# A change to a kernel

A Trainium2 kernel in Tile. Each change is traced through the code before it is run; then its result is given, and at the end why.

## The inputs

From the reference program:

~~~python
D_MODEL = 1024
BATCH = 1
SEQ = 512
DEPTH = 1
F32 = jnp.float32
CHUNK = 64
N_BRANCH = 4
BRANCH_WIDTH = D_MODEL
EPS = 1e-6
SSM_HEAD_DIM = 64
SSM_HEADS = BRANCH_WIDTH // SSM_HEAD_DIM
SSM_GROUPS = 4
SSM_STATE = 128
SSM_CONV = 4
SSM_XBC = BRANCH_WIDTH + 2 * SSM_GROUPS * SSM_STATE
LRU_BLOCKS = 16
LRU_BLOCK = BRANCH_WIDTH // LRU_BLOCKS
LRU_CONV = 4
LRU_C = 8.0
RET_HEADS = 8
RET_QK_DIM = 64
RET_V_DIM = BRANCH_WIDTH // RET_HEADS
RET_QK = RET_HEADS * RET_QK_DIM
ROPE_BASE = 10000.0
RWKV_HEAD = 64
RWKV_HEADS = BRANCH_WIDTH // RWKV_HEAD
RWKV_W_LORA = 64
RWKV_A_LORA = 64
RWKV_G_LORA = 128
RWKV_IN = 3 * BRANCH_WIDTH + RWKV_W_LORA + RWKV_A_LORA + RWKV_G_LORA
RWKV_LN_EPS = 64e-5
D_FF = 256 * ((8 * D_MODEL // 3 + 255) // 256)
FFN_CONV = 3
IN_SPLITS = (BRANCH_WIDTH, SSM_XBC, SSM_HEADS,
             BRANCH_WIDTH, BRANCH_WIDTH,
             RET_QK, RET_QK, BRANCH_WIDTH, BRANCH_WIDTH,
             RWKV_IN,
             N_BRANCH * D_MODEL)
def setup_inputs(seed=0):
    out = dict(first_inputs(seed))
    for name, value in second_inputs(seed + 1).items():
        if name != "x":
            out[name + "_2"] = value
    return out
def setup_inputs(seed=0):
    import zlib
    import numpy as np
    out = dict(_drawn_inputs(seed))
    spreads = {}
    factors = {'mix_norm_2': 8.0,
     'w_in_2': 5.684,
     'a_cmp_pos_k_2': 8.0,
     'a_cmp_w1_k_2': 8.0,
     'a_cmp_w2_k_2': 8.0,
     'a_cmp_pos_v_2': 8.0,
     'a_cmp_w1_v_2': 8.0,
     'a_cmp_w2_v_2': 8.0,
     'b_sinks_2': 64.0,
     'c_q_norm_2': 8.0,
     'c_w_q_up_2': 8.0,
     'c_kv_norm_2': 8.0,
     'c_w_kv_up_2': 8.0,
     'w_branch_gate_2': 8.0,
     'w_branch_a_2': 7.421,
     'w_branch_b_2': 8.0,
     'w_branch_c_2': 8.0,
     'w_out_2': 5.061,
     'ffn_norm_2': 52.82,
     'ple_norm_2': 64.0,
     'w_ple_gate_2': 39.464,
     'p_2': 8.0,
     'w_ple_proj_2': 8.0}
    for name, (base, spread) in spreads.items():
        noise = np.random.default_rng([zlib.crc32(name.encode()), seed]).standard_normal(out[name].shape)
        drawn = base * np.exp(spread * noise) if base else spread * noise
        out[name] = __import__('jax').numpy.asarray(drawn.astype(out[name].dtype))
    for name, factor in factors.items():
        out[name] = (out[name] * factor).astype(out[name].dtype)
    return out
~~~

## The kernel

This version passes the check below. Parts that the changes do not touch are left out, as marked.

~~~python
import itertools
import math
from contextlib import ExitStack
import concourse.bass as bass
import concourse.tile as tile
from concourse import mybir
from concourse.masks import make_identity
from concourse._compat import with_exitstack
F32 = mybir.dt.float32
F32R = mybir.dt.float32r
I32 = mybir.dt.int32
AF = mybir.ActivationFunctionType
ALU = mybir.AluOpType
AX = mybir.AxisListType
PSUM = bass.MemoryType.PSUM
DRAM = bass.MemoryType.DRAM
P = 128
S = 512
D = 1024
KC = D // P
EPS = 1e-6
FF1 = 2816
NFF = FF1 // P
# ... lines 24 to 29 stand in the diff
GC = math.sqrt(2.0 / math.pi)
def _param_layout():
    sizes = [
        ("norm_mix", 8), ("ssm_conv_w", 64), ("ssm_conv_b", 16), ("ssm_norm", 8), ("ssm_d", 8),
        ("lru_conv_w", 32), ("lru_conv_b", 8), ("lru_b_a", 8), ("lru_b_i", 8), ("lru_lam", 8),
        ("ret_norm", 8), ("rwkv_mu", 26), ("rwkv_w0", 8), ("rwkv_a0", 8), ("rwkv_k_k", 8),
        ("rwkv_k_a", 8), ("rwkv_r_k", 8), ("rwkv_ln_w", 8), ("rwkv_ln_b", 8), ("norm_ffn", 8),
        ("ffn_conv_w", 132), ("ffn_conv_b", 44), ("norm_final", 8),
        ("mix_norm_2", 16), ("ffn_norm_2", 16), ("ple_norm_2", 16), ("c_q_norm_2", 4),
# ... lines 39 to 59 left out
class Unit:
    def __init__(self, b, pool, T, n, sc, keys, mask, mw, v, out, gate=None, sink=None, add=False, done=None):
        self.__dict__.update(locals())
    def scores(self):
        b, n = self.b, self.n
        pt = b.psum()
        for lo, hi, prods in self.keys:
            for i, (q, k) in enumerate(prods):
# ... lines 68 to 70 left out
    def softmax(self):
# ... lines 72 to 74 left out
        mx, sm = b.t2("a2", T), b.t2("a2", T)
        nc.vector.tensor_reduce(mx, s, axis=AX.X, op=ALU.max)
        if self.sink is None:
            b.ts(mx, mx, -self.sc)
        else:
            b.ts(mx, mx, self.sc)
            b.tt(mx, mx, self.sink, ALU.max)
            es = b.t2("a2", T)
# ... lines 83 to 85 left out
        self.P = b.pt_(self.pool, "P")
# ... lines 87 to 89 left out
        if self.sink is not None:
            b.add(sm, sm, es)
        nc.vector.reciprocal(sm, sm)
        if self.gate is not None:
            b.mul(sm, sm, self.gate)
        self.coef = sm
    def transposes(self):
        b, w = self.b, self.T * self.n
        pt = b.psum()
# ... lines 99 to 101 left out
        b.act(self.PT[:, :w], pt[:, :w], AF.Copy)
    def values(self):
        b, T = self.b, self.T
        po = b.plt()
        nb = self.n // P
        for t in range(T):
            for k in range(nb):
                b.mm(po[:, 64 * t:64 * t + 64], self.PT[:, (t * nb + k) * P:(t * nb + k + 1) * P], self.v[t][k],
                     start=k == 0, stop=k == nb - 1)
        if self.add:
            for t in range(T):
                b.stt(self.out, po[:, 64 * t:64 * t + 64], self.coef[:, t:t + 1], self.out, ALU.mult, ALU.add)
        else:
            b.mul(self.out.rearrange("p (t d) -> p t d", t=T), po[:, :64 * T].rearrange("p (t d) -> p t d", t=T),
                  self.coef[:, :, None].to_broadcast([P, T, 64]))
        if self.done is not None:
            self.done()
class B:
    def __init__(self, ctx, tc, ap):
# ... lines 121 to 123 left out
        self.wr = e(tc.tile_pool(name="wr", bufs=NWR))
        self.wh = e(tc.tile_pool(name="wh", bufs=3))
        self.tiny = e(tc.tile_pool(name="tiny", bufs=4))
        self.hp = e(tc.tile_pool(name="hp", bufs=1, reuse_waits="tile"))
        self.pj = e(tc.tile_pool(name="pj", bufs=2, space=PSUM))
        self.ps = e(tc.tile_pool(name="ps", bufs=4, space=PSUM))
        self.pl = e(tc.tile_pool(name="pl", bufs=2, space=PSUM))
        self.dr = e(tc.tile_pool(name="dr", bufs=1, space=DRAM))
        self.n = 0
    def name(self, s):
        self.n += 1
        return f"{s}{self.n}"
    def act(self, out, in_, f, bias=0.0, scale=1.0, accum=None):
        if accum is None:
            return self.nc.scalar.activation(out, in_, f, bias=bias, scale=scale)
        return self.nc.scalar.activation(out, in_, f, bias=bias, scale=scale, accum_out=accum)
    def dma(self, out, in_):
        return self.nc.sync.dma_start(out, in_)
    def mm(self, out, lhsT, rhs, start=True, stop=True):
        return self.nc.tensor.matmul(out, lhsT, rhs, start=start, stop=stop)
    def tt(self, out, a, b, op):
        return self.nc.vector.tensor_tensor(out, a, b, op=op)
    def mul(self, out, a, b):
        return self.tt(out, a, b, ALU.mult)
    def add(self, out, a, b):
        return self.tt(out, a, b, ALU.add)
# ... lines 150 to 155 left out
    def stt(self, out, a, s, b, op0=ALU.mult, op1=ALU.mult):
        return self.nc.vector.scalar_tensor_tensor(out, a, s, b, op0=op0, op1=op1)
# ... lines 158 to 160 left out
    def psum(self):
        return self.ps.tile([P, S], F32, tag="ps", name=self.name("ps"))
    def pjt(self):
        return self.pj.tile([P, S], F32, tag="pj", name=self.name("pj"))
    def plt(self):
        return self.pl.tile([P, S], F32, tag="pl", name=self.name("pl"))
    def split(self, hi, lo, src, scale=None):
# ... lines 168 to 174 left out
        raw = self.wr.tile([P, 1024], F32, tag="wr", name=self.name("wr"))
        self.dma(raw[:, :n], src)
        hi = self.wh.tile([P, 1024], F32R, tag="whi", name=self.name("whi"))
        lo = self.wh.tile([P, 1024], F32R, tag="wlo", name=self.name("wlo"), bufs=2)
# ... lines 179 to 181 left out
        (wh, wl), (xh, xl) = ws, xs
        self.mm(out, wh, xh, start=first, stop=False)
        self.mm(out, wh, xl, start=False, stop=False)
        self.mm(out, wl, xh, start=False, stop=last)
    def pmm(self, w, off, x, kc, m=P):
        (hi, lo), (xh, xl) = w, x
        pt = self.pjt()
# ... lines 189 to 192 left out
    def proj(self, src, x, kc=KC, m=P):
        return self.pmm(self.wtile(src, kc * m), 0, x, kc, m)
# ... lines 195 to 199 left out
    def rstd_rows(self, sq, dst, n=D):
        pt = self.psum()
# ... lines 202 to 210 left out
        pr = self.psum()
# ... lines 212 to 217 left out
        self.act(e, ax, AF.Exp, scale=-1.0)
# ... lines 219 to 268 left out
    def first_norm(self):
        self.new_h()
        with self.tc.tile_pool(name="n1", bufs=1, reuse_waits="tile") as pool:
# ... lines 272 to 288 left out
    def rwkv_setup(self, pool):
        nc = self.nc
        self.rk = {}
# ... lines 292 to 295 left out
        self.PC = self.cp1.tile([P, 8, 8], F32, name="PC")
        self.NPC = self.cp1.tile([P, 8, 8], F32, name="NPC")
# ... lines 298 to 317 left out
        self.act(t, ps, AF.Copy, scale=self.dpar["mu1"][:, ch:ch + 1])
# ... lines 319 to 325 left out
        self.act(self.sg, t, AF.Tanh, scale=0.5)
# ... lines 327 to 333 left out
    def rwkv_core(self, pool, p):
# ... lines 335 to 339 left out
        rk = self.rk
# ... lines 341 to 343 left out
        self.act(u, psw, AF.Tanh, bias=self.dpar["w0h"][:, p:p + 1], scale=0.5)
# ... lines 345 to 348 left out
        self.act(Pt, cum, AF.Exp, scale=-CDEC)
        self.act(cum, cum, AF.Exp, scale=CDEC)
# ... lines 351 to 355 left out
        self.act(a, psa, AF.Tanh, bias=self.dpar["a0h"][:, p:p + 1], scale=0.5)
# ... lines 357 to 359 left out
        self.act(sq, k, AF.Square, scale=self.par("rwkv_k_k", p))
# ... lines 361 to 369 left out
        KR = pool.tile([P, 8, 2, 64], F32, tag="KR", name=self.name("KR"), bufs=2)
# ... lines 371 to 375 left out
        self.act(a, a, AF.Identity, scale=self.par("rwkv_k_a", p), bias=self.dpar["ka1"][:, p:p + 1])
# ... lines 377 to 390 left out
        BO = pool.tile([P, 8, 2, 64], F32, tag="BO", name=self.name("BO"))
        KV = pool.tile([P, 8, 64], F32, tag="KV", name=self.name("KV"))
        AR = pool.tile([P, 8, 2, 64], F32, tag="AR", name=self.name("AR"))
        yield
        for hf in range(2):
            bd = self.bd[hf]
            h4 = slice(4 * hf, 4 * hf + 4)
            for src, n in ((kk, "b"), (k, "k")):
                for h in range(2):
                    q = slice(64 * h, 64 * h + 64)
                    self.mul(bd[n][q, :, q], c3(src)[q, h4], c3(cum)[q, h4])
            ps1, ps2 = self.psum(), self.psum()
            for i in range(4):
                nc.tensor.transpose(ps1[:, i * P:(i + 1) * P], bd["b"][:, i], self.ident)
            bN = pool.tile([P, 4, P], F32, tag="bN", name=self.name("bN"), bufs=2)
            self.act(bN.rearrange("p c t -> p (c t)"), ps1, AF.Copy)
            self.dma(rk["bN"][p][:, h4], bN)
# ... lines 408 to 410 left out
            self.act(kN.rearrange("p c t -> p (c t)"), ps2, AF.Copy)
            g1, g2 = self.psum(), self.psum()
            for i in range(4):
                self.mm(g1[:, i * P:(i + 1) * P], bd["b"][:, i],
                        KR[:, 4 * hf + i].rearrange("p a t -> p (a t)"))
            m = self.con["maskb"].rearrange("p (a t) -> p a t", a=2)
            g4 = lambda t: t.rearrange("p (c a t) -> p c a t", c=4, a=2)
            self.mul(AR[:, h4], g4(g1), m[:, None].to_broadcast([P, 4, 2, 64]))
            for i in range(4):
                self.mm(g2[:, i * P:(i + 1) * P], bd["k"][:, i],
                        KR[:, 4 * hf + i].rearrange("p a t -> p (a t)"))
            m = self.con["maskk"].rearrange("p (a t) -> p a t", a=2)
            for h in range(2):
                q = slice(64 * h, 64 * h + 64)
                self.mul(bd["br"][q, :, :, q], g4(g2)[q], m[q, None].to_broadcast([64, 4, 2, 64]))
            yield
            bo, kv = self.psum(), self.psum()
            for i in range(4):
                c = 4 * hf + i
# ... lines 430 to 433 left out
            self.act(BO[:, h4].rearrange("p c a t -> p (c a t)"), bo, AF.Copy)
            self.mul(KV[:, h4], kv[:, :256].rearrange("p (c t) -> p c t", c=4),
                     self.PC[:, p, h4, None].to_broadcast([P, 4, 64]))
            yield
        self.dma(rk["AR"][p], AR)
        for h in range(2):
            q = slice(64 * h, 64 * h + 64)
            self.dma(rk["A"][(2 * p + h) * 8:(2 * p + h) * 8 + 8].rearrange("c s t -> s c t"), AR[q, :, 0, :])
        self.dma(rk["BO"][p], BO)
        self.dma(rk["KV"][p], KV)
        yield
    def rwkv_inverse(self, pool):
        nc = self.nc
        T, Ad = self.rk["T"], self.rk["A"]
# ... lines 448 to 450 left out
        half = lambda b: slice(32 * b, 32 * b + 32)
# ... lines 452 to 478 left out
        q = lambda e: slice(32 * e, 32 * e + 32)
# ... lines 480 to 484 left out
        for k in range(4):
# ... lines 486 to 490 left out
            pw = self.psum()
# ... lines 492 to 494 left out
                nc.vector.tensor_copy(bw[q(e), :, q(e)], pw[q(e), :256].rearrange("p (g t) -> p g t", g=8))
            yield
            px = self.psum()
            for g in range(8):
                self.mm(px[:, 32 * g:32 * g + 32], bw[:, g], xr[:, 1, 8 * k + g])
            self.act(o[:, 8 * k:8 * k + 8].rearrange("p g t -> p (g t)"), px[:, :256], AF.Copy, scale=-1.0)
        for e in range(4):
            self.dma(rows(T[:, :32, 32:], e), o[q(e)])
# ... lines 503 to 565 stand in the diff
        mean = t8("om")
        nc.vector.tensor_reduce(mean, o, axis=AX.X, op=ALU.add)
        self.ts(mean, mean, 1.0 / 64)
        self.sub(o, o, mean[:, :, None].to_broadcast([P, 8, 64]))
        sq = pool.tile([P, 8, 64], F32, tag="osq", name=self.name("osq"))
        self.act(sq, o, AF.Square)
        ss = t8("oss")
        nc.vector.tensor_reduce(ss, sq, axis=AX.X, op=ALU.add)
# ... lines 574 to 580 stand in the diff
                self.mm(pt[q, c * 64:(c + 1) * 64], o[q, c], self.ident[q, q])
        t = pool.tile([P, S], F32, tag="ot", name=self.name("ot"))
        self.act(t, pt, AF.Identity, scale=self.par("rwkv_ln_w", p), bias=self.par("rwkv_ln_b", p))
# ... lines 584 to 590 stand in the diff
    def conv4(self, pool, ps, w, n, ch, b, tag, bufs=2, taps=4):
        t = pool.tile([P, S], F32, tag=tag, name=self.name(tag), bufs=bufs)
        col = lambda j: w[:, j * n + ch:j * n + ch + 1]
        self.act(t, ps, AF.Identity, scale=col(taps - 1), bias=b)
        for j in range(1, taps):
            self.stt(t[:, j:], ps[:, :S - j], col(taps - 1 - j), t[:, j:], ALU.mult, ALU.add)
        return t
    def lru(self, pool, c, y):
        nc = self.nc
        e = lambda tag, bufs=1: pool.tile([P, S], F32, tag=tag, name=self.name(tag), bufs=bufs)
        ps = self.proj(self.w1(26 + 2 * c + 1), self.h)
# ... lines 602 to 606 left out
        pr, pi = self.psum(), self.psum()
        self.mm(pr, wg[:, 0], xc)
        self.mm(pi, wg[:, 1], xc)
        w = e("lw")
        self.act(w, pr, AF.Tanh, bias=self.dpar["bah"][:, c:c + 1], scale=0.5)
        sp = self.dpar["sp4"][:, c:c + 1]
        self.act(w, w, AF.Identity, scale=sp, bias=sp)
        ti = e("lti")
        self.act(ti, pi, AF.Tanh, bias=self.dpar["bih"][:, c:c + 1], scale=0.5)
        self.stt(xc, ti, 1.0, xc, ALU.add, ALU.mult)
        a = e("la")
        self.act(a, w, AF.Exp, scale=-1.0)
        self.act(w, w, AF.Tanh)
        self.act(ti, a, AF.Square)
        self.stt(w, ti, 1.0, w, ALU.add, ALU.mult)
        self.act(w, w, AF.Sqrt, scale=0.25)
        self.mul(xc, xc, w)
        hs = e("lh")
        nc.vector.tensor_tensor_scan(hs, a, xc, 0.0, op0=ALU.mult, op1=ALU.add)
        yield
        pg = self.proj(self.w1(26 + 2 * c), self.h)
        g = e("lg")
        self.act(g, pg, AF.Square, scale=math.sqrt(0.044715))
        self.stt(g, g, 1.0, pg, ALU.add, ALU.mult)
        self.act(g, g, AF.Tanh, scale=GC)
        self.stt(g, g, 1.0, pg, ALU.add, ALU.mult)
        yo = e("ly", 2)
        self.stt(yo, hs, 0.5, g)
        self.dma(y[c], yo)
        yield
    def silu_gate(self, pool, ps, tag, tmp, bufs=1):
        z = pool.tile([P, S], F32, tag=tmp[0], name=self.name(tag), bufs=tmp[1])
        self.act(z, ps, AF.Copy, scale=0.5)
        t = pool.tile([P, S], F32, tag=tag, name=self.name(tag), bufs=bufs)
        self.act(t, z, AF.Tanh)
        self.stt(t, t, 1.0, z, ALU.add, ALU.mult)
        return t
    def ssm_setup(self, pool, tmp):
        nc, dr = self.nc, self.dr
        pt = self.proj(self.ap["w_dt"], self.h, m=16)
# ... lines 647 to 654 left out
        pn = self.psum()
        for b in range(4):
            nc.tensor.transpose(pn[:, b * 16:(b + 1) * 16], raw[:, b * P:(b + 1) * P], self.ident[:16, :16])
        x, ax, q1, q2, q3 = (t64("dt%d" % i) for i in range(5))
        nc.vector.tensor_copy(x, pn[:, :64])
# ... lines 660 to 665 left out
        pd = self.psum()
# ... lines 667 to 669 left out
        self.act(dA, pd[:16], AF.Copy, scale=sv[:, 3:4])
# ... lines 671 to 673 left out
        nc.vector.tensor_tensor_scan(cum, self.con["scanm"][:16], dA, 0.0, op0=ALU.mult, op1=ALU.add)
# ... lines 675 to 694 left out
        for src, dst in ((mid, self.midN), (de, self.deN)):
            pq = self.psum()
# ... lines 697 to 700 left out
        dec = pool.tile([16, 4], F32, name="sdec")
        self.add(dec, tot[:, :, 0], tot[:, :, 1])
# ... lines 703 to 710 left out
    def ssm_conv(self, pool, i, ch, tag, bufs):
        ps = self.proj(self.w1(i), self.h)
        t = self.conv4(pool, ps, self.dpar["scw"], 16, ch, self.dpar["scb"][:, ch:ch + 1], "scv", 2)
        th = pool.tile([P, S], F32, tag="stmp", name=self.name("sth"), bufs=2)
# ... lines 715 to 718 left out
    def ssm_group(self, pool, g, y):
        nc = self.nc
        base = 42 + 6 * g
        blk = lambda b: slice(b * P, (b + 1) * P)
# ... lines 723 to 728 left out
        bN = pool.tile([P, 4, P], F32, tag="sBN", name=self.name("sBN"))
# ... lines 730 to 741 left out
        for j in range(2):
            px = self.psum()
            for b in range(4):
                nc.tensor.transpose(px[:, blk(b)], xs[j][:, blk(b)], self.ident)
# ... lines 746 to 751 left out
        for b in range(3):
            pst = self.psum()
            self.mm(pst[:, :256], bN[:, b], xde[:, b].rearrange("p h e -> p (h e)"))
# ... lines 755 to 761 left out
        for j in range(2):
            ch = 2 * g + j
            py = self.plt()
            for e in range(2):
# ... lines 766 to 768 left out
                for b in range(4):
                    self.ts(row[:, blk(b)], row[:, blk(b)], self.midN[:, b, h:h + 1], 0.0, ALU.subtract, ALU.min)
                self.act(row, row, AF.Exp)
                self.mul(row, row, cb.rearrange("p b l -> p (b l)"))
                for b in range(4):
                    self.mm(py[64 * e:64 * e + 64, blk(b)], xdt[:, b, 2 * j + e], row[:, blk(b)])
            po = self.psum()
            for b in range(1, 4):
                self.mm(po[:, blk(b)], hp[:, b - 1, 2 * j:2 * j + 2].rearrange("p h e -> p (h e)"), cT[:, blk(b)])
# ... lines 778 to 781 left out
            self.stt(yt, xs[j], self.par("ssm_d", ch), py, ALU.mult, ALU.add)
            self.mul(er[:, P:], er[:, P:], po[:, P:])
            self.add(yt[:, P:], yt[:, P:], er[:, P:])
            z = self.silu_gate(pool, self.proj(self.w1(base + 4 + j), self.h), "sz", ("stmp", 2))
# ... lines 786 to 794 left out
    def rope(self, pool, ps, cos, sin, half, rows, tag, bufs=1, tmp=(("ropr", 1), ("rops", 1))):
        raw = pool.tile([P, S], F32, tag=tmp[0][0], name=self.name("rr"), bufs=tmp[0][1])
        self.act(raw[:rows], ps[:rows], AF.Copy)
# ... lines 798 to 808 left out
    def stack(self, pool, src, e, tag, bufs=1):
        t = pool.tile([P, S], F32R, tag=tag, name=self.name(tag), bufs=bufs)
        q, o = slice(64 * e, 64 * e + 64), slice(64 - 64 * e, 128 - 64 * e)
        self.act(t[q], src[q], AF.Copy)
        self.tt(t[o], src[q], t[q].bitcast(F32), ALU.subtract)
        return t
    def dup(self, pool, src, e, tag, bufs=1):
        th = pool.tile([P, S], F32R, tag=tag + "h", name=self.name(tag), bufs=bufs)
        tl = pool.tile([P, S], F32R, tag=tag + "l", name=self.name(tag), bufs=bufs)
        q, o = slice(64 * e, 64 * e + 64), slice(64 - 64 * e, 128 - 64 * e)
        self.act(th[q], src[q], AF.Copy)
        self.act(th[o], src[q], AF.Copy)
        self.tt(tl[q], src[q], th[q].bitcast(F32), ALU.subtract)
        self.tt(tl[o], src[q], th[q].bitcast(F32), ALU.subtract)
        return th, tl
    def ret_pair(self, pool, j, y):
        nc = self.nc
        base = 66 + 4 * j
        blk = lambda b: slice(b * P, (b + 1) * P)
        q = self.rope(pool, self.proj(self.w1(base), self.h), self.con["cos"], self.con["sin"], 32, P, "rq")
        yield
        k = self.rope(pool, self.proj(self.w1(base + 1), self.h), self.con["cos"], self.con["sin"], 32, P, "rk")
# ... lines 831 to 833 left out
        wv = [self.wtile(self.ap["w_rv"][2 * j + hf]) for hf in range(2)]
        for b in range(4):
            o = pv[b // 2][:, (b % 2) * 256:(b % 2) * 256 + 256]
            for kc in range(KC):
                wh, wl = wv[kc // 4]
                ws = slice((kc % 4) * 256, (kc % 4 + 1) * 256)
                self.mm3(o, (self.h[0][kc][:, blk(b)], self.h[1][kc][:, blk(b)]), (wh[:, ws], wl[:, ws]),
                         kc == 0, kc == KC - 1)
            if b % 2:
                yield
        for i in range(2):
            self.act(vN[:, 2 * i:2 * i + 2].rearrange("p b e -> p (b e)"), pv[i], AF.Copy)
        for e in range(2):
            h = 2 * j + e
            dec = pool.tile([P, S], F32, tag="rdec", name=self.name("rdec"), bufs=1)
            self.dma(dec, self.ap["ret_decay"][h])
            ks = self.stack(pool, k, e, "rks")
            qh, ql = self.dup(pool, q, e, "rqd")
            pr = pool.tile([P, 1280], F32, tag="rpr", name=self.name("rpr"))
# ... lines 853 to 862 stand in the diff
                    self.mm(py[:, blk(l)], pr[:, off[i] + (l - i) * P:off[i] + (l - i + 1) * P], vN[:, i, e * P:(e + 1) * P],
                            start=i == 0, stop=i == l)
            yield
            p3 = py.rearrange("p (b e) -> p b e", b=4)
            t4 = lambda tag: self.tiny.tile([P, 4], F32, tag=tag, name=self.name(tag))
            mean = t4("rm")
            nc.vector.tensor_reduce(mean, p3, axis=AX.X, op=ALU.add)
            self.ts(mean, mean, 1.0 / P)
# ... lines 871 to 878 left out
            self.mul(yc, yc, rs[:, :, None].to_broadcast([P, 4, P]))
            pt = self.psum()
            for b in range(4):
                nc.tensor.transpose(pt[:, blk(b)], yc[:, b], self.ident)
            g = self.silu_gate(pool, self.proj(self.w1(base + 2 + e), self.h), "rg", ("rops", 1))
            self.stt(g, pt, self.par("ret_norm", h), g)
            self.dma(y[h], g)
            yield
# ... lines 887 to 893 stand in the diff
            self.dma(t, y[c])
# ... lines 895 to 906 stand in the diff
            else:
                self.stt(th, th, 1.0, pb, ALU.add, ALU.mult)
                self.add(self.merged[j], self.merged[j], th)
            yield
    def norm_in(self, pool, c, x, w, acc, tag="nsq", bufs=2):
        if c == 0:
            self.act(acc, x, AF.Square)
        else:
# ... lines 915 to 917 left out
        if w is not None:
# ... lines 919 to 922 left out
    def spill(self):
        return self.dr.tile([KC, P, S], F32, name=self.name("xs"))
    def out_proj(self, pool, w, m, xres, gain, g0, tag="xr", bufs=4):
        self.new_h()
        acc = pool.tile([P, S], F32, tag=tag, name=self.name("acc"), bufs=bufs)
        xs = self.spill()
        for j in range(KC):
            po = self.proj(w[j], m)
            xr = pool.tile([P, S], F32, tag=tag, name=self.name("xr"), bufs=bufs)
            self.dma(xr, xres[j])
            self.add(xr, po, xr)
            self.dma(xs[j], xr)
            self.norm_in(pool, j, xr, self.par(gain, g0 + j), acc, tag, bufs)
        self.new_row(acc)
        self.x = xs
    def ffn(self, up, down, conv, pool, done, mid=None):
        groups = ((0, 8), (8, 16), (16, 22))
        t2 = lambda tag, bufs=2: pool.tile([P, S], F32, tag=tag, name=self.name(tag), bufs=bufs)
        xa = [pool.tile([P, S], F32, tag="xa", name=self.name("xa"), bufs=KC) for _ in range(KC)]
        fw, fb = PAR["ffn_conv_w"][0], PAR["ffn_conv_b"][0]
        def ups(q):
            lo, hi = groups[q]
            g = tuple([pool.tile([P, S], F32R, tag=t, name=self.name(t), bufs=16) for _ in range(lo, hi)]
                      for t in ("gh", "gl"))
            for c in range(lo, hi):
                pv = self.proj(up[2 * c], self.h)
                v = t2("fv")
# ... lines 950 to 952 left out
                pg = self.proj(up[2 * c + 1], self.h)
                z = t2("fg")
                self.mul(z, pg, self.row)
                th = t2("fth")
                if conv:
                    z = self.conv4(pool, z, self.dpar["fcw"], 44, NFF + c, self.dpar["fcb"][:, NFF + c:NFF + c + 1],
                                   "fcg", 1, 3)
                    self.act(th, z, AF.Tanh)
                else:
                    self.act(th, z, AF.Tanh, scale=0.5)
                self.stt(th, th, 1.0, z, ALU.add, ALU.mult)
                self.mul(th, th, v)
                self.split(g[0][c - lo], g[1][c - lo], th, scale=None if conv else 0.5)
            return g
        def downs(q, g):
            lo, hi = groups[q]
            for j in range(KC):
                pt = self.proj(down[j][:, lo * P:hi * P], g, kc=hi - lo)
# ... lines 971 to 976 left out
        if mid is not None:
# ... lines 978 to 983 left out
    def embeddings(self, pool):
        self.emb = [self.spill() for _ in range(2)]
        for i in range(2):
            ph, pl = [], []
            for u in range(2):
                t = pool.tile([P, S], F32, tag="fv", name=self.name("pT"), bufs=2)
                self.dma(t, self.ap["pT"][i][:, u])
                ph.append(pool.tile([P, S], F32R, tag="gh", name=self.name("ph"), bufs=16))
                pl.append(pool.tile([P, S], F32R, tag="gl", name=self.name("pl"), bufs=16))
                self.split(ph[u], pl[u], t)
            for j in range(KC):
                pp = self.proj(self.ap["w_pp"][KC * i + j], (ph, pl), 2)
                t = pool.tile([P, S], F32, tag="fg", name=self.name("fg"), bufs=2)
                self.act(t, pp, AF.Copy)
                self.dma(self.emb[i][j], t)
                yield
    def mid_norm(self, pool, xa, acc):
        row = pool.tile([P, S], F32, name="mrow")
        fill = self.embeddings(pool)
        self.rstd_rows(acc, row)
        for _ in range(4):
            next(fill)
# ... lines 1006 to 1008 left out
        for c in range(KC):
            self.stt(xa[c], xa[c], self.par("norm_final", c), row)
            self.dma(self.x[c], xa[c])
            self.norm_in(pool, c, xa[c], self.par("mix_norm_2", c), acc2)
            next(fill)
        _drain(fill)
        self.new_row(acc2)
    def block1(self, dbg=None):
        tc = self.tc
        ys = [self.dr.tile([KC, P, S], F32, name=f"y{m}") for m in range(4)]
        def drain(g):
            for _ in g:
                pass
        def chain(gs):
            for g in gs:
                yield from g
        def weave(main, fill, ratio):
            n, live = 0.0, True
            for _ in main:
                n += 1.0 / ratio
                while live and n >= 1.0:
                    live = next(fill, self) is not self
                    n -= 1.0
            return fill
        with tc.tile_pool(name="r1", bufs=1, reuse_waits="tile") as pool, tc.tile_pool(name="lr", bufs=1, reuse_waits="tile") as lp:
# ... lines 1034 to 1036 left out
            drain(self.rwkv_proj(pool, 0))
            for p in range(8):
                fill = chain(([self.rwkv_proj(pool, p + 1)] if p < 7 else []) + [self.lru(lp, p, ys[1])])
                drain(weave(self.rwkv_core(pool, p), fill, R1W))
        with tc.tile_pool(name="sm", bufs=1, reuse_waits="tile") as sp, ExitStack() as st:
            with tc.tile_pool(name="s0", bufs=1, reuse_waits="tile") as tmp:
                self.ssm_setup(sp, tmp)
            ip = st.enter_context(tc.tile_pool(name="iv", bufs=1, reuse_waits="tile"))
            rp = st.enter_context(tc.tile_pool(name="rt", bufs=1, reuse_waits="tile"))
            fill = chain([f for g in range(4) for f in (self.ssm_group(sp, g, ys[0]), self.ret_pair(rp, g, ys[2]))])
            inv = self.rwkv_inverse(ip)
            drain(weave(inv, fill, 1.0))
            drain(fill)
            ssrow = self.cp1.tile([P, S], F32, name="ssrow")
            self.rstd_rows(self.ssacc, ssrow)
        with tc.tile_pool(name="bp", bufs=1, reuse_waits="tile") as bp:
            self.xp = bp
# ... lines 1054 to 1088 stand in the diff
            def done(j, x):
                self.norm_in(pool, j, x, None, acc)
                xa.append(x)
            if dbg:
                for m in range(4):
                    self.dma(dbg["y%d" % m], ys[m])
                self.dma(dbg["xa"], self.x)
            self.ffn(self.ap["ffn_up"], self.ap["ffn_down"], True, pool, done, lambda: self.rope_tables(pool))
# ... lines 1097 to 1112 left out
    def rope_tables(self, tmp):
# ... lines 1114 to 1116 left out
        pos = tmp.tile([P, S], F32, name="posf")
        nc.vector.tensor_copy(pos, pi32)
# ... lines 1119 to 1122 left out
        for _ in range(3):
            q = 2.0 ** (math.floor(math.log2(rest)) - 9)
            parts.append(math.floor(rest / q) * q)
            rest -= parts[-1]
        parts.append(rest)
        self.rope_t = {}
        for n, i in (("64", 0), ("32", 2)):
            ang = tmp.tile([P, S], F32, tag="ang", name="ang" + n)
            k = tmp.tile([P, S], F32, tag="angk", name="angk" + n)
            self.ts(ang, pos, fr[:, i:i + 1])
            for unit in (4096.0, 1.0):
                self.ts(k, ang, 1.0 / (2.0 * math.pi * unit), magic, ALU.mult, ALU.add)
                self.ts(k, k, magic, unit, ALU.subtract, ALU.mult)
                for c in parts:
                    self.stt(ang, k, -c, ang, ALU.mult, ALU.add)
# ... lines 1138 to 1143 left out
            self.ts(wrap, k, math.pi, 2.0 * math.pi, ALU.is_gt, ALU.mult)
# ... lines 1145 to 1150 left out
    def rope_load(self, pool, n, row):
        out = []
        for d in self.rope_t[n]:
            t = pool.tile([P, S], F32, tag="csr", name=self.name("csr"), bufs=2)
            self.dma(t, d)
            if row is not None:
                self.mul(t, t, row)
            out.append(t)
        return out
    def t2(self, tag, n=2, bufs=12):
# ... lines 1161 to 1165 left out
    def rope2(self, pool, pt, cs, half, tag="ra", bufs=2):
        o = pool.tile([P, S], F32, tag=tag, name=self.name("ro"), bufs=bufs)
        self.act(o, pt, AF.Copy)
        sw = pool.tile([P, S], F32, tag="rb", name=self.name("rb"), bufs=2)
# ... lines 1170 to 1176 left out
    def row_evac(self, pool, pt, tag="ra", bufs=2, rows=P):
# ... lines 1178 to 1180 left out
    def to_tokens(self, pool, src, tag, rows=P, n=P, bufs=1):
        pt = self.psum()
# ... lines 1183 to 1186 left out
        self.act(t[:, :, :rows], pt[:, :4 * n].rearrange("p (b n) -> p b n", b=4)[:, :, :rows], AF.Copy)
        return t
    def compress(self, pool, i, src, kv, out):
        nc = self.nc
        pos = pool.tile([P, 2, 16], F32, tag="cpos", name=self.name("cpos"))
        self.dma(pos, self.ap["cmp_pos"][2 * i + kv])
        cc = pool.tile([P, 16, 2, 32], F32, tag="kd", name=self.name("cc"), bufs=4)
        nc.vector.memset(cc[:, :, :, 31:32], 0.0)
        for lp in range(2):
            for g in range(2):
                q = slice(64 * g, 64 * g + 64)
                v = src[q]
                v = bass.AP(tensor=v.tensor, offset=v.offset + lp, ap=[v.ap[0], [2, 16], [16, 31]])
                self.add(cc[64 * lp:64 * lp + 64, :, g, :31], v, pos[q, lp, :, None].to_broadcast([64, 16, 31]))
# ... lines 1201 to 1203 left out
            w = self.wr.tile([P, 1024], F32, tag="wr", name=self.name("wr"))
# ... lines 1205 to 1212 left out
        self.act(g, x, AF.Square, scale=math.sqrt(0.044715))
        self.stt(g, g, 1.0, x, ALU.add, ALU.mult)
        self.act(g, g, AF.Tanh, scale=GC)
        self.stt(g, g, 1.0, x, ALU.add, ALU.mult)
        yield
        pt = self.psum()
# ... lines 1219 to 1223 left out
    def attn_a_setup(self, pool, i):
# ... lines 1225 to 1227 left out
        pj = lambda c: self.proj(wi(c), self.h)
# ... lines 1229 to 1247 left out
        for g in range(2):
            kd.append([pool.tile([P, 2, S], F32R, tag="kd", name=self.name("kd"), bufs=4) for _ in range(2)])
# ... lines 1250 to 1287 left out
        self.act(gN, gl, AF.Tanh, scale=0.5)
# ... lines 1289 to 1321 left out
        pt = self.psum()
# ... lines 1323 to 1325 left out
    def attn_a(self, pool, o):
        nc, a = self.nc, self.A
        sc = 64 ** -0.5
        blk = lambda b: slice(b * P, (b + 1) * P)
        oN = self.new_on(pool)
        for j in range(4):
# ... lines 1332 to 1352 left out
            po = self.plt()
# ... lines 1354 to 1375 left out
    def attn_b_setup(self, pool, i):
        w = self.ap["w_in2"]
        pj = lambda c: self.proj(w[i * 20 + c], self.h)
# ... lines 1379 to 1388 left out
        for c in range(4):
            b["q"].append(self.dr.tile([P, S], F32, name=self.name("dq")))
# ... lines 1391 to 1393 left out
    def attn_b(self, pool, i, o):
        a = self.Bb
        sc = 64 ** -0.5
        blk = lambda b: slice(b * P, (b + 1) * P)
# ... lines 1398 to 1417 left out
    def attn_c_setup(self, pool, i):
        w = self.ap["w_in2"]
        pj = lambda c: self.proj(w[i * 20 + c], self.h)
# ... lines 1421 to 1430 left out
        for n, c0, gn in (("q", 16, "c_q_norm_2"), ("k", 18, "c_kv_norm_2")):
            xs, sq = [], []
            for u in range(2):
                x = self.row_evac(pool, pj(c0 + u))
                sq.append(pool.tile([P, S], F32, tag="rb", name=self.name("rb"), bufs=2))
# ... lines 1436 to 1441 left out
            for u in range(2):
                self.stt(xs[u], xs[u], self.par(gn, 2 * i + u), row)
                hi.append(pool.tile([P, S], F32R, tag="c%sh" % n, name=self.name("ch"), bufs=2))
                lo.append(pool.tile([P, S], F32R, tag="c%sl" % n, name=self.name("cl"), bufs=2))
# ... lines 1446 to 1449 left out
        for c in range(2):
            c_["pe"].append(self.dr.tile([P, S], F32, name=self.name("dpe")))
# ... lines 1452 to 1455 left out
    def attn_c(self, pool, i, o):
        nc, a = self.nc, self.C
        sc = 96 ** -0.5
        blk = lambda b: slice(b * P, (b + 1) * P)
# ... lines 1460 to 1511 left out
    def gates2(self, pool, i):
        for j in range(3 * KC):
            pg = self.proj(self.ap["w_bg"][i * 24 + j], self.h)
# ... lines 1515 to 1531 left out
    def block2(self):
        tc = self.tc
        with tc.tile_pool(name="cp2", bufs=1, reuse_waits="tile") as self.cp2:
# ... lines 1535 to 1537 left out
    def weave(self, main, fill, ratio):
        n, live = 0.0, True
        for _ in main:
            n += 1.0 / ratio
            while live and n >= 1.0:
                live = next(fill, self) is not self
                n -= 1.0
    def layer2(self, i, last):
        tc = self.tc
        drain, chain = _drain, _chain
        with tc.tile_pool(name="at", bufs=1, reuse_waits="tile") as pool:
            drain(self.attn_a_setup(pool, i))
            oa = self.new_o(pool)
            self.gs = []
            gates = self.gates2(pool, i)
            fill = chain([self.attn_b_setup(pool, i), self.attn_c_setup(pool, i), itertools.islice(gates, NG)])
            self.weave(self.attn_a(pool, oa), fill, 2.0)
            drain(fill)
# ... lines 1556 to 1558 left out
            fill = self.branch2(pool, i, 0, oa, gates)
            self.weave(self.attn_b(pool, i, ob), fill, 1.0)
            drain(fill)
            oc = self.new_o(pool)
            fill = self.branch2(pool, i, 1, ob, gates)
            self.weave(self.attn_c(pool, i, oc), fill, 2.2)
            drain(fill)
            drain(self.branch2(pool, i, 2, oc, gates))
# ... lines 1567 to 1572 left out
        with tc.tile_pool(name="ff2", bufs=1, reuse_waits="tile") as pool:
# ... lines 1574 to 1587 left out
            for j in range(KC):
                pg = self.proj(self.ap["w_pg"][KC * i + j], h)
# ... lines 1590 to 1592 left out
                pp = pool.tile([P, S], F32, tag="fv", name=self.name("pp"), bufs=2)
# ... lines 1594 to 1610 left out
    for _ in g:
# ... lines 1612 to 1623 left out
def tile_two_blocks(ctx: ExitStack, tc: tile.TileContext, ap):
# ... lines 1625 to 1627 left out
    with tc.tile_pool(name="cp1", bufs=1, reuse_waits="tile") as b.cp1:
# ... lines 1629 to 1631 left out
def _np_consts(np):
# ... lines 1633 to 1650 left out
    dec = np.exp(lg[:, None, None] * np.abs(lf - sp)) * (lf // 64 >= sp // 64) * 64 ** -0.5
# ... lines 1652 to 1675 left out
def _arrays(np, i):
# ... lines 1677 to 1731 left out
    pos = np.stack([np.stack([v["a_cmp_pos_" + t][l] for t in "kv"]) for l in range(2)])
    pos = pos.reshape(4, 16, 2, 64).transpose(0, 3, 2, 1)
# ... lines 1734 to 1777 left out
~~~

## The check

Each version is built for the chip and then run in the instruction-level simulator with its race detector on. The run must end, and the outputs must be finite and agree with the reference within bounds. A version can fail by a data race, a semaphore race, a deadlock, NaN or inf, wrong values, a read of memory that it has not written, or a refusal by the build. The simulator fills memory that was never written with NaN and refuses most reads of bytes that still belong to an earlier tile. Tile gives a tile its slot at its first write; tiles of one tag take their slots in the order in which the code first writes them, while other ready work may be reordered; a deadlock over slots is found when the kernel is built.

## Change 1, to the kernel above

~~~diff
--- before.py
+++ after.py
@@ -24,6 +24,9 @@
 NW2 = 3
 NWR = 3
 NG = 6
+NG1 = 4
+SLOTS = 3
+R2W = 2.0
 R1W = 1.0
 NP = {"P": 3, "PT": 2}
 CDEC = 0.5 * math.exp(-0.5)
@@ -503,63 +506,73 @@
         yield
     def rwkv_scan_setup(self, pool):
         self.zb = []
-        for i in range(2):
+        for i in range(SLOTS):
             t = {}
-            for n in ("ka", "rt", "rb", "tt"):
-                t[n] = pool.tile([P, 4, P], F32, name=f"zb_{n}{i}")
+            for n, sh in (("kr", [P, 4, 2, P]), ("rb", [P, 4, P]), ("tt", [P, 4, P])):
+                t[n] = pool.tile(sh, F32, name=f"zb_{n}{i}")
                 self.nc.gpsimd.memset(t[n], 0.0)
             self.zb.append(t)
     def rwkv_load(self, pool, p, hf):
-        rk, z = self.rk, self.zb[p % 2]
+        rk, z = self.rk, self.zb[p % SLOTS]
         h4 = slice(4 * hf, 4 * hf + 4)
         for h in range(2):
             q = slice(64 * h, 64 * h + 64)
             o = (2 * p + h) * 8 + 4 * hf
             self.dma(z["tt"][q, :, q], rk["T"][o:o + 4].rearrange("c s t -> s c t"))
-            self.dma(z["ka"][q, :, q], rk["KR"][p][q, h4, 0, :])
-            self.dma(z["rt"][q, :, q], rk["KR"][p][q, h4, 1, :])
+            self.dma(z["kr"][q, :, :, q], rk["KR"][p][q, h4])
             self.dma(z["rb"][q, :, q], rk["AR"][p][q, h4, 1, :])
-        bN = pool.tile([P, 4, P], F32, tag="sbN", name=self.name("sbN"), bufs=2)
-        BO = pool.tile([P, 4, 2, 64], F32, tag="sBO", name=self.name("sBO"), bufs=2)
-        KV = pool.tile([P, 4, 64], F32, tag="sKV", name=self.name("sKV"), bufs=2)
+        bN = pool.tile([P, 4, P], F32, tag="sbN", name=self.name("sbN"), bufs=SLOTS)
+        BO = pool.tile([P, 4, 2, 64], F32, tag="sBO", name=self.name("sBO"), bufs=SLOTS)
+        KV = pool.tile([P, 4, 64], F32, tag="sKV", name=self.name("sKV"), bufs=SLOTS)
         self.dma(bN, rk["bN"][p][:, h4])
         self.dma(BO, rk["BO"][p][:, h4])
         self.dma(KV, rk["KV"][p][:, h4])
         return z, bN, BO, KV
-    def rwkv_step(self, pool, p, c, st, ld, po):
+    def rwkv_step(self, pool, p, c, st, ld, bank):
         z, bN, BO, KV = ld
         i = c % 4
-        s64 = lambda tag, bufs=4: pool.tile([P, 64], F32, tag=tag, name=self.name(tag), bufs=bufs)
+        s64 = lambda tag: pool.tile([P, 64], F32, tag=tag, name=self.name(tag),
+                                    bufs=2 * SLOTS if tag == "st" else SLOTS + 1)
         if c == 0:
             Z = BO[:, 0, 0, :]
         else:
-            pz = self.psum()
-            self.mm(pz[:, :64], z["ka"][:, i], st)
+            pz = bank[:, 0:64]
+            self.mm(pz, z["kr"][:, i, 0], st)
             Z = s64("Z")
-            self.add(Z, pz[:, :64], BO[:, i, 0, :])
-        pu = self.psum()
-        self.mm(pu[:, :64], z["tt"][:, i], Z)
+            self.add(Z, pz, BO[:, i, 0, :])
+        pu = bank[:, 64:128]
+        self.mm(pu, z["tt"][:, i], Z)
         U = s64("U")
-        self.act(U, pu[:, :64], AF.Copy)
-        o = po[:, c * 64:(c + 1) * 64]
+        self.act(U, pu, AF.Copy)
+        ns = None
+        if c < 7:
+            if c == 0:
+                t2 = KV[:, 0]
+            else:
+                t2 = s64("t2")
+                self.stt(t2, st, self.PC[:, p, c:c + 1], KV[:, i], ALU.mult, ALU.add)
+            pn = bank[:, 128:192]
+            self.mm(pn, bN[:, i], U)
+            ns = s64("st")
+            self.stt(ns, pn, self.NPC[:, p, c:c + 1], t2, ALU.mult, ALU.add)
+        o = bank[:, 256 + 64 * i:320 + 64 * i]
         self.mm(o, z["rb"][:, i], U, start=True, stop=c == 0)
         if c:
-            self.mm(o, z["rt"][:, i], st, start=False, stop=True)
-        if c == 7:
-            return None
-        if c == 0:
-            t2 = KV[:, 0]
-        else:
-            t2 = s64("t2")
-            self.stt(t2, st, self.PC[:, p, c:c + 1], KV[:, i], ALU.mult, ALU.add)
-        pn = self.psum()
-        self.mm(pn[:, :64], bN[:, i], U)
-        ns = s64("st")
-        self.stt(ns, pn[:, :64], self.NPC[:, p, c:c + 1], t2, ALU.mult, ALU.add)
+            self.mm(o, z["kr"][:, i, 1], st, start=False, stop=True)
         return ns
-    def rwkv_half(self, o, po, ld, hf):
-        h4 = slice(4 * hf, 4 * hf + 4)
-        self.add(o[:, h4], po.rearrange("p (c t) -> p c t", c=8)[:, h4], ld[2][:, :, 1, :])
+    def rwkv_scan(self, pool, p, y):
+        o = pool.tile([P, 8, 64], F32, tag="o", name=self.name("o"), bufs=SLOTS)
+        st = None
+        for hf in range(2):
+            ld = self.rwkv_load(pool, p, hf)
+            bank = self.psum()
+            for c in range(4 * hf, 4 * hf + 4):
+                st = self.rwkv_step(pool, p, c, st, ld, bank)
+                yield
+            h4 = slice(4 * hf, 4 * hf + 4)
+            self.add(o[:, h4], bank[:, 256:].rearrange("p (c t) -> p c t", c=4), ld[2][:, :, 1, :])
+        self.rwkv_out(pool, p, o, y)
+        yield
     def rwkv_out(self, pool, p, o, y):
         nc = self.nc
         t8 = lambda tag: self.tiny.tile([P, 8], F32, tag=tag, name=self.name(tag))
@@ -574,7 +587,7 @@
         rs = t8("ors")
         self.rsqrt(rs, ss, 1.0 / 64, 64e-5)
         self.mul(o, o, rs[:, :, None].to_broadcast([P, 8, 64]))
-        pt = self.psum()
+        pt = self.plt()
         for c in range(8):
             for h in range(2):
                 q = slice(64 * h, 64 * h + 64)
@@ -584,7 +597,7 @@
         bv = pool.tile([P, S], F32, tag="obv", name=self.name("obv"))
         self.dma(bv, self.rk["bv"][p])
         self.add(t, t, bv)
-        pg = self.psum()
+        pg = self.plt()
         self.mm(pg, self.g2[:, p * P:(p + 1) * P], self.sg)
         self.mul(t, t, pg)
         self.dma(y[p], t)
@@ -853,10 +866,11 @@
             off = (0, 512, 896, 1152)
             for i in range(4):
                 n = S - i * P
+                w = max(n, 256)
                 pt = self.psum()
-                self.mm(pt[:, :n], ks[:, blk(i)], qh[:, i * P:], start=True, stop=False)
-                self.mm(pt[:, :n], ks[:, blk(i)], ql[:, i * P:], start=False, stop=True)
-                self.mul(pr[:, off[i]:off[i] + n], pt[:, :n], dec[:, :n])
+                self.mm(pt[:, :w], ks[:, blk(i)], qh[:, S - w:], start=True, stop=False)
+                self.mm(pt[:, :w], ks[:, blk(i)], ql[:, S - w:], start=False, stop=True)
+                self.mul(pr[:, off[i]:off[i] + n], pt[:, w - n:w], dec[:, :n])
             py = self.plt()
             for l in range(4):
                 for i in range(l + 1):
@@ -887,7 +901,14 @@
     def new_y(self, pool):
         return tuple([pool.tile([P, S], F32R, tag=t, name=self.name(t), bufs=KC) for _ in range(KC)]
                      for t in ("yh", "yl"))
-    def branch(self, pool, m, y, norm=None):
+    def gates1(self, pool):
+        for j in range(4 * KC):
+            pg = self.proj(self.ap["w_gate"][j], self.h)
+            th = pool.tile([P, S], F32, tag="gth", name=self.name("gth"), bufs=NG1)
+            self.act(th, pg, AF.Tanh, scale=0.5)
+            self.gs.append(th)
+            yield
+    def branch(self, pool, m, y, gates, norm=None):
         yh, yl = self.new_y(pool)
         for c in range(KC):
             t = pool.tile([P, S], F32, tag="yraw", name=self.name("yraw"), bufs=2)
@@ -895,12 +916,11 @@
             if norm is not None:
                 self.stt(t, t, self.par(norm[0], c), norm[1])
             self.split(yh[c], yl[c], t)
-            if c % 2:
+        for j in range(KC):
+            if len(self.gs) < NG1:
+                next(gates, None)
                 yield
-        for j in range(KC):
-            pg = self.proj(self.ap["w_gate"][m * KC + j], self.h)
-            th = pool.tile([P, S], F32, tag="gth", name=self.name("gth"), bufs=2)
-            self.act(th, pg, AF.Tanh, scale=0.5)
+            th = self.gs.pop(0)
             pb = self.proj(self.ap["w_branch"][m * KC + j], (yh, yl))
             if m == 0:
                 self.stt(self.merged[j], th, 1.0, pb, ALU.add, ALU.mult)
@@ -1054,35 +1074,28 @@
             self.merged = [self.xp.tile([P, S], F32, tag="x", name=self.name("mg"), bufs=KC) for _ in range(KC)]
             with tc.tile_pool(name="r2", bufs=1, reuse_waits="tile") as pool:
                 self.rwkv_scan_setup(pool)
-                fill = chain([self.branch(bp, 0, ys[0], ("ssm_norm", ssrow)), self.branch(bp, 1, ys[1]),
-                              self.branch(bp, 2, ys[2])])
+                self.gs = []
+                gates = self.gates1(bp)
+                fill = chain([itertools.islice(gates, NG1), self.branch(bp, 0, ys[0], gates, ("ssm_norm", ssrow)),
+                              self.branch(bp, 1, ys[1], gates), self.branch(bp, 2, ys[2], gates),
+                              itertools.islice(gates, NG1)])
                 def scans():
-                    for pp in range(4):
-                        prs = (2 * pp, 2 * pp + 1)
-                        pos = [self.plt(),
-                               self.plt()]
-                        os = [pool.tile([P, 8, 64], F32, tag="o", name=self.name("o"), bufs=2) for _ in prs]
-                        st = [None, None]
-                        for hf in range(2):
-                            lds = [self.rwkv_load(pool, p, hf) for p in prs]
-                            for c in range(4 * hf, 4 * hf + 4):
-                                for i, p in enumerate(prs):
-                                    st[i] = self.rwkv_step(pool, p, c, st[i], lds[i], pos[i])
-                                yield
-                            for i in range(2):
-                                self.rwkv_half(os[i], pos[i], lds[i], hf)
-                        for i, p in enumerate(prs):
-                            self.rwkv_out(pool, p, os[i], ys[3])
+                    todo, live, n = list(range(8)), [], 0
+                    while todo or live:
+                        if todo and len(live) < SLOTS and (n % 3 == 0 or not live):
+                            live.append(self.rwkv_scan(pool, todo.pop(0), ys[3]))
+                        n += 1
+                        for g in list(live):
+                            if next(g, self) is self:
+                                live.remove(g)
                         yield
-                for _ in range(6):
-                    next(fill)
-                drain(weave(scans(), fill, 1.0))
+                drain(weave(scans(), fill, R2W))
                 drain(fill)
-            drain(self.branch(bp, 3, ys[3]))
+            drain(self.branch(bp, 3, ys[3], gates))
             mh, ml = self.new_y(bp)
             for c in range(KC):
                 self.split(mh[c], ml[c], self.merged[c], scale=0.5)
-            self.out_proj(bp, self.ap["w_out"], (mh, ml), self.ap["xT"], "norm_ffn", 0)
+            self.out_proj(bp, self.ap["w_out"], (mh, ml), self.ap["xT"], "norm_ffn", 0, "gth", NG1)
         with tc.tile_pool(name="ff", bufs=1, reuse_waits="tile") as pool:
             acc = pool.tile([P, S], F32, name="acc1")
             xa = []
~~~

### Trace

1. The diff, hunk by hunk.
   - Constants: `NG1 = 4`, `SLOTS = 3`, `R2W = 2.0`.
   - Scan setup: three zeroed sets, with `kr` `[P,4,2,P]` replacing `ka` and `rt`.
   - Load: one DMA fills both planes of `kr`; `sbN`, `sBO`, `sKV` get 3 slots.
   - Step: `pz`, `pu`, `pn` and four `o` blocks share one `ps` bank. State work precedes the `o` matmuls.
   - `rwkv_scan`: a generator per head pair, `o` with 3 slots.
   - `rwkv_out`: `pt` and `pg` move from tag `ps` to `pl`.
   - `ret_pair`: matmul width at least 256.
   - `gates1`/`branch`: gates become a queue `self.gs` over tag `gth`, 4 slots.
   - `block1`: staggered scans, new fill chain, `out_proj` on tag `gth`.

2. Do the `zb` sets clash? `rwkv_load` picks `self.zb[p % SLOTS]`. A scan takes ten `next` calls: eight steps, one for the output, one to end. Scans 0, 1, 2 start at n = 0, 3, 6. Scan 0 is removed in the trip that begins with n = 9, and scan 3 starts at n = 12. Scan 1 ends at 12 and scan 4 starts at 15. Completion is in starting order, so set `p % 3` is free when pair p+3 loads; `len(live) < SLOTS` closes this.

3. Is the merged DMA shaped right? `z["kr"][q, :, :, q]` is [64,4,2,64], and `rk["KR"][p][q, h4]` is [64,4,2,64] by the removed indexing `[q, h4, 0, :]`. Plane 0 is the former `ka`, plane 1 the former `rt`. The off-diagonal blocks are zeroed by the `memset` of all of `kr`. Sound.

4. Does one bank for four kinds of product break the accumulation? The Trainium skill's PSUM page says a `first_mm` matmul clears the bits of the whole bank on its quadrants, not the data. The only two-matmul group is `o`: `start=True, stop=c == 0`, then `start=False` on the next line. The code writes no matmul into that bank between them. Both need only `U` and the old `st`, so the second is ready as soon as the first is issued. `pz`, `pu`, `pn` are single matmuls, and finished `o` data stays. As for DVE reading `pn` while PE writes `o`, Tile serializes two engines on one bank of a tensor. No fault follows from the printed order.

5. Slots in `ps`: at most three live scans hold one bank each, of four, and a scan's first bank has its last read (`self.add(o[:, h4], ...)`) before its second is written. `sbN`, `sBO` and `sKV` follow the same pattern: three live halves on three slots. `st` needs at most two per scan, 6 slots. `o` has three, first written at the fifth call, one per live scan. `pl` has 2 slots; `rwkv_out` uses `pt` then `pg`, and no printed line of the fill takes `pl`. No cycle here.

6. `ret_pair`: for i = 3, n = 128 and w = 256. The matmul takes `qh[:, 256:]`, and the wanted columns 384 to 511 land at `pt[:, 128:256]`, which is `pt[:, w - n:w]`. For i = 0, 1, 2 w = n. Values are unchanged.

7. Is `gs` ever longer than the slots of `gth`? The slots are `bufs=NG1`, 4. The fill begins with `itertools.islice(gates, NG1)`: gates 0 to 3, queue 4.
   - Branch 0, j = 0: `len(self.gs) < NG1` is false; the pop leaves 3. j = 1: one produced, 4; pop leaves 3. At j = 7: produced 4 + 7 = 11, popped 8, queue 3.
   - Branch 1: each of 8 trips produces and pops one. Produced 19, popped 16, queue 3.
   - Branch 2: produced 27, popped 24, queue 3 (gates 24, 25, 26).
   - The chain then ends with a second `itertools.islice(gates, NG1)`, which has no length test and takes four: gates 27, 28, 29, 30. The queue is 7.
   `drain(fill)` runs all of this before `self.branch(bp, 3, ys[3], gates)` is traced, whatever the ratio `R2W`.

8. Can seven live tiles exist on four slots? Tiles 24 to 27 take the four slots. Tile 28's first write, `self.act(th, pg, AF.Tanh, scale=0.5)`, needs one of them released. The earliest release is gate 24's, whose last accesses are in branch 3, j = 0: `self.stt(th, th, 1.0, pb, ...)` and the add into `merged`.

9. Can that `stt` run first, out of code order? It needs `pb = self.proj(self.ap["w_branch"]...)`, and `proj` goes through `pmm`, which takes `pt = self.pjt()`. Tag `pj` has two slots, first written in code order. Before `pb` come the `pg` tiles of gates 28, 29 and 30. Those of 28 and 29 fill both `pj` slots and are read only by their Tanh writes, which wait for `gth`. Gate 30's `pg` finds no `pj` slot, and `pb` comes after it. So `pb` waits for gate 28's activation, that waits for the release of gate 24, and that waits for `pb`: a closed cycle. No reordering breaks it, because both tags keep code order. Gate 31 is not even reached; branch 3 finds queue 7 and skips `next`.

10. The remaining places. In `out_proj` on `gth`, `acc`, `xr` and the temporary of `norm_in` share 4 slots, the count the default tag had. Popped order equals `m*KC + j`, so values would match. Space: `r2` grows by 8 KiB for the sets, 5 KiB for the loads, 2 KiB for `o` and 0.5 KiB for the small tiles; `gth` adds 4 KiB and the `xr` tag drops 8 KiB. The total cannot be formed, since `cp1` and `hp` allocations are left out.

11. Weighing. The scan rewrite and the widened retention product hold on the printed lines. The second `islice` raises the gate queue to seven over four slots, on every schedule, and the two `pj` slots close the cycle. The build's slot allocation should find the deadlock before anything runs. A space refusal remains a small, unprovable alternative.

Verdict before the run: it deadlocks (chance of passing: 3 in 100).

### Result

The version deadlocked.

~~~text
DeadlockException: Deadlock detected!
Tile gth1854_9844 (needed by I-9845, InstActivation from kernel.py::141) is waiting for a slot of tag 'gth' of pool 'bp' (bufs=4); all of that tag's slots are held by gth1822_9613, gth1831_9679, gth1840_9745, gth1849_9811.
Tile pj1863_9885 (needed by I-9886, InstMatmult from kernel.py::146) is waiting for a slot of tag 'pj' of pool 'pj' (bufs=2); all of that tag's slots are held by pj1853_9819, pj1858_9852.
Tile whi1898_10029 (needed by I-10031, InstActivation from kernel.py::141) is waiting for a slot of tag 'whi' of pool 'wh' (bufs=3); all of that tag's slots are held by whi1861_9881, whi1890_9963, whi1894_9996.
Tile wlo1895_9997 (needed by I-9999, InstTensorTensor from kernel.py::148) is waiting for a slot of tag 'wlo' of pool 'wh' (bufs=2); all of that tag's slots are held by wlo1862_9882, wlo1891_9964.
Tile wr1905_10093 (needed by I-10094, InstDMACopy from kernel.py::144) is waiting for a slot of tag 'wr' of pool 'wr' (bufs=3); all of that tag's slots are held by wr1893_9994, wr1897_10027, wr1901_10060.
If the tiles on a line above must be live at the same time, raise bufs= for their tag or give some of them another tag.
  line 1786, in kernel: with tile.TileContext(nc) as tc:
~~~

## Trying a fix

Steps 7 to 9 found this fault: `gth1854` is gate 28, its four holders gates 24 to 27, and `pj1853` and `pj1858`, held for gates 28 and 29, stop gate 30's `pj1863`. The closing `islice` must add one gate to three, not `NG1`.

~~~diff
--- before.py
+++ after.py
@@ -1079,5 +1079,5 @@
                 fill = chain([itertools.islice(gates, NG1), self.branch(bp, 0, ys[0], gates, ("ssm_norm", ssrow)),
                               self.branch(bp, 1, ys[1], gates), self.branch(bp, 2, ys[2], gates),
-                              itertools.islice(gates, NG1)])
+                              itertools.islice(gates, 1)])
                 def scans():
                     todo, live, n = list(range(8)), [], 0
~~~

The queue enters branch 3 with gates 24 to 27, exactly four slots. Trip j = 0 produces none and releases gate 24; the next four trips produce gates 28 to 31, each after a release, so no gate stands between a full queue and its `pb`. The patch adds no space. What remains is what the deadlock may have hidden: the shared scan banks. They look likely to hold. Chance of passing: 85 in 100.

The patched version passed the check.

The run confirms that the deadlock is gone and that the build places the larger pools; the patched version was not run on a chip. The patch cures the fault for the check. It gives up producing gates 28 to 30 before branch 3 starts, and keeps gate 27 ahead. The "must" in the text before the patch is too strict. With two gates only gate 28 would wait, holding one `pj` slot, and on the printed lines `pb` could take the other and release gate 24. That count was not run. The scan banks, the merged load and the wider retention product passed only together, so no one of them is proven alone.

## Why change 1 failed

The rule that decides the case is that tiles of one tag get their slots at first write, in code order. It comes from the check's description. A producer traced ahead of its consumer is safe on that tag while it leaves no more live tiles than the tag has slots and the consumer needs no further slot of the tag before it releases one. Beyond that its next tiles wait, and the build deadlocks if the consumer that would release a slot needs a second tag all of whose slots the waiting producers hold.

Before the change each trip of `branch` made one gate and used it in the same trip, so the two slots of `gth` always sufficed.

On a chip. The build stops while the instructions are being ordered, so no program exists and nothing reaches a chip.

The trace in hindsight. The verdict of a deadlock was right, and steps 7 to 9 decided it.

Step 9 has one false remark: "Gate 31 is not even reached; branch 3 finds queue 7 and skips `next`". Pops take the queue 7, 6, 5, 4, 3, so only j = 0 to 3 skip; at j = 4 the test holds and gate 31 is traced. The cycle does not depend on it.

The space refusal left open in steps 10 and 11 is settled: the patched version, with the same tags and slot counts, built. Step 10's view of `norm_in` rests partly on left-out lines. The pass also bears out steps 2 to 6 as far as that check goes.

To carry over. When a generator fills a queue of pool tiles ahead of use, count the queue at the end of each consumer and at every prefetch that lacks the length test, and compare the peak with the tag's `bufs`. Then check whether the consumer needs another tag, here `pj`, that the waiting producers already hold.
